# A change to a kernel

A Trainium2 kernel in Tile. Each change is traced through the code before it is run; then its result is given, and at the end why.

## The inputs

From the reference program:

~~~python
D_MODEL = 4096
BATCH = 1
SEQ = 256
DEPTH = 1
MIX_WIDTH = D_MODEL
ML_HEADS = 8
ML_DV = MIX_WIDTH // 2 // ML_HEADS
ML_DQK = ML_DV // 2
ML_WIDTH = ML_HEADS * ML_DV
ML_QK_WIDTH = ML_HEADS * ML_DQK
ML_CHUNK = 64
ML_CONV = 4
NSA_HEADS = 16
NSA_HD = (MIX_WIDTH - ML_WIDTH) // NSA_HEADS
NSA_GROUPS = 4
NSA_HPG = NSA_HEADS // NSA_GROUPS
NSA_WIDTH = NSA_HEADS * NSA_HD
NSA_KV_WIDTH = NSA_GROUPS * NSA_HD
CMP_STRIDE = 16
CMP_LEN = 2 * CMP_STRIDE
CMP_HIDDEN = 2 * NSA_HD
SEL_LEN = 64
SEL_TOPK = 16
SEL_QBLOCK = 64
WIN = 512
WIN_QBLOCK = 128
N_BRANCH = 3
REL_BUCKETS = 32
REL_MAX_DIST = 128
PLE_DIM = 256
EPS = 1e-6
NEG_INF = -1e30
FORCE_SCORE = 1e4
IN_SPLITS = (ML_QK_WIDTH, ML_QK_WIDTH, ML_WIDTH, ML_WIDTH, ML_WIDTH, ML_HEADS, ML_HEADS,
             NSA_WIDTH, NSA_KV_WIDTH, NSA_KV_WIDTH, NSA_KV_WIDTH, NSA_KV_WIDTH,
             NSA_KV_WIDTH, NSA_KV_WIDTH, NSA_HEADS * N_BRANCH, NSA_WIDTH)
IN_WIDTH = sum(IN_SPLITS)
_drawn_inputs = setup_inputs
def setup_inputs(seed: int = 0) -> dict:
    key = jax.random.key(seed)
    ks = jax.random.split(key, 20)
    L = DEPTH
    def nrm(k, shape, s):
        return s * jax.random.normal(k, shape, jnp.float32)
    return {
        'x': nrm(ks[0], (BATCH, SEQ, D_MODEL), 1.0),
        'p': nrm(ks[1], (DEPTH, BATCH, SEQ, PLE_DIM), 1.0),
        'norm_w': 1.0 + nrm(ks[2], (L, D_MODEL), 0.05),
        'w_in': nrm(ks[3], (L, D_MODEL, IN_WIDTH), D_MODEL ** -0.5),
        'ml_conv_w': nrm(ks[4], (L, ML_CONV, 2 * ML_QK_WIDTH), ML_CONV ** -0.5),
        'ml_i_bias': nrm(ks[5], (L, ML_HEADS), 0.1),
        'ml_f_bias': 3.0 + nrm(ks[6], (L, ML_HEADS), 0.5),
        'ml_head_norm_w': 1.0 + nrm(ks[7], (L, ML_HEADS, ML_DV), 0.05),
        'nsa_q_norm_w': 1.0 + nrm(ks[8], (L, NSA_HD), 0.05),
        'nsa_k_norm_w': 1.0 + nrm(ks[9], (L, N_BRANCH, NSA_HD), 0.05),
        'cmp_pe_k': nrm(ks[10], (L, CMP_LEN, NSA_HD), 0.1),
        'cmp_pe_v': nrm(ks[11], (L, CMP_LEN, NSA_HD), 0.1),
        'cmp_k_w1': nrm(ks[12], (L, CMP_LEN * NSA_HD, CMP_HIDDEN), (CMP_LEN * NSA_HD) ** -0.5),
        'cmp_k_w2': nrm(ks[13], (L, CMP_HIDDEN, NSA_HD), CMP_HIDDEN ** -0.5),
        'cmp_v_w1': nrm(ks[14], (L, CMP_LEN * NSA_HD, CMP_HIDDEN), (CMP_LEN * NSA_HD) ** -0.5),
        'cmp_v_w2': nrm(ks[15], (L, CMP_HIDDEN, NSA_HD), CMP_HIDDEN ** -0.5),
        'rel_bias': nrm(ks[16], (REL_BUCKETS, NSA_HEADS), 0.5),
        'w_out': nrm(ks[17], (L, MIX_WIDTH, D_MODEL), MIX_WIDTH ** -0.5),
        'ple_proj': nrm(ks[18], (L, PLE_DIM, D_MODEL), PLE_DIM ** -0.5),
        'ple_gate': nrm(ks[19], (L, D_MODEL, D_MODEL), D_MODEL ** -0.5),
    }
def setup_inputs(seed=0):
    import zlib
    import numpy as np
    out = dict(_drawn_inputs(seed))
    spreads = {}
    factors = {'ml_i_bias': 64.0,
     'ml_head_norm_w': 5.669,
     'nsa_q_norm_w': 8.0,
     'nsa_k_norm_w': 8.0,
     'cmp_pe_k': 8.0,
     'cmp_pe_v': 5.381,
     'rel_bias': 6.063}
    for name, (base, spread) in spreads.items():
        noise = np.random.default_rng([zlib.crc32(name.encode()), seed]).standard_normal(out[name].shape)
        drawn = base * np.exp(spread * noise) if base else spread * noise
        out[name] = __import__('jax').numpy.asarray(drawn.astype(out[name].dtype))
    for name, factor in factors.items():
        out[name] = (out[name] * factor).astype(out[name].dtype)
    return out
~~~

## The kernel

This version passes the check below.

~~~python
from collections import deque
from contextlib import ExitStack
import numpy as np
import concourse.bass as bass
import concourse.tile as tile
from concourse import mybir
from concourse._compat import with_exitstack
from concourse.masks import make_identity
F32 = mybir.dt.float32
F32R = mybir.dt.float32r
AF = mybir.ActivationFunctionType
OP = mybir.AluOpType
AX = mybir.AxisListType
S = 256
D = 4096
EPS = 1e-6
NEG = -1e30
NCMP = 15
HD = 128
COLS = {"kc": 10256, "vc": 10768, "ks": 11280, "vs": 11792, "kw": 12304, "vw": 12816}
COLS.update({f"nz{i}": 13376 + 512 * i for i in range(4)})
COLS.update({f"nq{i}": 8208 + 512 * i for i in range(4)})
COLS.update({f"mq{i}": 512 * i for i in range(2)})
COLS.update({f"mk{i}": 1024 + 512 * i for i in range(2)})
COLS.update({f"mv{i}": 2048 + 512 * i for i in range(4)})
COLS.update({f"mo{i}": 4096 + 512 * i for i in range(4)})
COLS.update({f"mz{i}": 6144 + 512 * i for i in range(4)})
ORDER = ["kc", "vc", "small", "ks", "kw", "vs", "vw",
         "nz0", "nq0", "nz1", "mz0", "nq1", "nz2", "mz1", "nq2", "nz3", "mz2", "nq3", "mz3",
         "mq0", "mk0", "mv0", "mv1", "mq1", "mk1", "mv2", "mv3", "mo0", "mo1", "mo2", "mo3"]
WIDE = [n for n in ORDER if n != "small"]
LOOK = 2
XN = (14, 17, 20, 23)
RAWB = 5
@with_exitstack
def hymba_block(ctx: ExitStack, tc: tile.TileContext, a, out: bass.AP):
    nc = tc.nc
    MM = nc.tensor.matmul
    cp = ctx.enter_context(tc.tile_pool(name="consts", bufs=1))
    wk = ctx.enter_context(tc.tile_pool(name="work", bufs=1))
    psp = ctx.enter_context(tc.tile_pool(name="psum", bufs=1, space=bass.MemoryType.PSUM))
    drp = ctx.enter_context(tc.tile_pool(name="dram", bufs=1, space=bass.MemoryType.DRAM))
    ctx.enter_context(tc.manual_schedule())
    def side(i, shape):
        return psp.tile(shape, F32, tag=f"sd{i}", name=f"sd{i}")
    def utile(shape):
        return wk.tile(shape, F32, tag="u", name="u", bufs=3)
    def sqtile(shape):
        return wk.tile(shape, F32, tag="sq", name="sq")
    def stile(shape):
        return wk.tile(shape, F32, tag="s", name="s", bufs=3)
    def pttile(shape):
        return wk.tile(shape, F32, tag="pt", name="pt", bufs=2)
    def small(shape, tag, bufs=2):
        return wk.tile(shape, F32, tag=tag, name=tag, bufs=bufs)
    def const(name, shape):
        t = cp.tile(shape, F32, name=name + "_c")
        nc.gpsimd.dma_start(t, a[name])
        return t
    nw = cp.tile([128, 32], F32, name="nw")
    nc.scalar.dma_start(nw, a["nw"])
    warm = utile([128, 512])
    nc.vector.memset(warm, 0.0)
    nc.scalar.activation(warm[:, 0:1], warm[:, 1:2], AF.Copy)
    wps = side(3, [128, 512])
    for _ in range(3):
        MM(wps, warm[:, 128:256], warm, start=True, stop=True)
    idn = cp.tile([128, 128], F32, name="idn")
    make_identity(nc, idn)
    epst = cp.tile([128, 1], F32, name="epst")
    nc.gpsimd.memset(epst, EPS)
    ones = cp.tile([8, 128], F32, name="ones")
    nc.gpsimd.memset(ones, 1.0)
    rel33 = cp.tile([33, 16], F32, name="rel33")
    nc.gpsimd.memset(rel33, NEG)
    nc.gpsimd.dma_start(rel33[0:32, :], a["rel"])
    oh = sqtile([33, 864])
    nc.gpsimd.dma_start(oh, a["onehot"])
    qnw = const("qnw", [128, 1])
    knw = const("knw", [128, 3])
    pe = const("pe", [128, 2, 32])
    gb = const("gbias", [8, 2])
    mask01 = const("mask01", [128, 2, NCMP])
    future = const("future", [128, 128])
    fold = const("fold", [128, 64])
    cwt = const("convw", [128, 16, 4])
    hnw = const("hnw", [128, 16])
    w2 = const("w2", [128, 4, 128])
    rt = cp.tile([128, 2], F32, name="rt")
    cw = cp.tile([128, 3], F32, name="cw")
    biasc = cp.tile([128, 23, 16], F32, name="biasc")
    nc.gpsimd.memset(biasc[:, 15:23], NEG)
    gi = cp.tile([128, 2, 64], F32, name="gi")
    sg = cp.tile([128, 2, 48], F32, name="sg")
    kct = cp.tile([128, 4, NCMP], F32, name="kct")
    vcmp = cp.tile([128, 4, 128], F32, name="vcmp")
    mrow = cp.tile([8, 256], F32, name="mrow")
    gt = cp.tile([128, 3, 8], F32, name="gt")
    em = cp.tile([128, 2, 8], F32, name="em")
    hss = cp.tile([128, 2, 8], F32, name="hss")
    rr = cp.tile([128, 2, 8], F32, name="rr")
    rext_d = drp.tile([16, 128, 384], F32, name="rext_d")
    fifo, urgent = deque(), deque()
    done = set()
    def step():
        for queue in (urgent, fifo):
            while queue:
                try:
                    next(queue[0])
                    return True
                except StopIteration:
                    queue.popleft()
        return False
    def require(flag):
        n = 0
        while flag not in done:
            n += 1
            assert step() and n < 10000, flag
    def rsqrt(dst, src, n):
        nc.scalar.activation(dst, src, AF.Sqrt, scale=1.0 / n, bias=epst[0:dst.shape[0]])
        nc.vector.reciprocal(dst, dst)
    def scaled(dst, ps, t, eng):
        if eng:
            nc.scalar.activation(dst, ps, AF.Copy, scale=rt[:, t:t + 1])
        else:
            nc.vector.tensor_scalar(dst, ps, rt[:, t:t + 1], None, op0=OP.mult)
    nat = [None] * 4
    def t_rms():
        ssq = small([128, 2, 4], "ssq")
        for j in range(4):
            while f"xn{j}" not in done:
                yield
            for t in range(2):
                nc.scalar.activation(nat[j][:, t], nat[j][:, t], AF.Square, accum_out=ssq[:, t, j:j + 1])
                yield
        ss = small([128, 2], "ss")
        nc.vector.tensor_reduce(ss, ssq, axis=AX.X, op=OP.add)
        yield
        rsqrt(rt, ss, D)
        yield
    def t_tables():
        nc.vector.tensor_scalar(cw, knw, qnw[:, 0:1], HD ** -0.5, op0=OP.mult, op1=OP.mult)
        p0 = side(0, [16, 384])
        MM(p0, rel33, oh[:, 0:384], start=True, stop=True)
        p1 = side(1, [128, 15, 16])
        for c in range(15):
            i0 = 384 + 128 - 16 * c - 31 + 255
            MM(p1[:, c, :], oh[:, i0:i0 + 128], rel33, start=True, stop=True)
            if c % 5 == 4:
                yield
        rext = stile([16, 384])
        nc.vector.tensor_copy(rext, p0)
        nc.gpsimd.dma_start(rext_d, rext[:, None, :].to_broadcast([16, 128, 384]))
        nc.vector.tensor_copy(biasc[:, 0:15], p1)
        yield
    def evac_u(ps, flag):
        u = utile([128, 2, 512])
        scaled(u[:, 0], ps[0], 0, True)
        scaled(u[:, 1], ps[1], 1, False)
        done.add(flag)
        return u
    def transposed(u, t):
        p = side(t, [128, 4, 128])
        for i in range(4):
            nc.tensor.transpose(p[:, i, :], u[:, t, i * 128:(i + 1) * 128], idn)
        return p
    held = {}
    def t_c(ps, flag, kv):
        u = evac_u(ps, flag)
        yield
        ct = wk.tile([128, 4, 256], F32, tag="qt", name="ct", bufs=2)
        held[f"c{kv}"] = ct
        pp = [transposed(u, 0), transposed(u, 1)]
        yield
        nc.scalar.activation(ct[:, :, 0:128], pp[0], AF.Copy)
        nc.vector.tensor_copy(ct[:, :, 128:256], pp[1])
        yield
    xq = [None] * 4
    def t_xp():
        for q in range(4):
            raw = utile([128, 8, 120])
            for kv in range(2):
                o = 16 * (q // 2)
                v = held[f"c{kv}"][:, :, o:o + 240].rearrange("p g (b l) -> p g b l", l=16)
                l0 = 8 * (q % 2)
                for g in range(4):
                    nc.vector.tensor_tensor(
                        raw[:, :, kv * 60 + g * 15:kv * 60 + (g + 1) * 15].rearrange("p l b -> p b l"),
                        v[:, g, :, l0:l0 + 8],
                        pe[:, kv, None, 8 * q:8 * q + 8].to_broadcast([128, 15, 8]), op=OP.add)
                yield
            xq[q] = wk.tile([128, 2, 8, 120], F32R, tag=f"nat{q}", name=f"xq{q}")
            nc.scalar.activation(xq[q][:, 0], raw, AF.Copy)
            nc.vector.tensor_sub(xq[q][:, 1], raw, xq[q][:, 0])
            done.add(f"xq{q}")
            yield
    def t_small(ps, flag):
        st = stile([128, 256])
        nc.vector.tensor_copy(st, ps[0][:, 0:256])
        done.add(flag)
        yield
        p = side(0, [128, 2, 64])
        for t in range(2):
            MM(p[:, t, :], st[:, t * 128:(t + 1) * 128], fold, start=True, stop=True)
        yield
        for t in range(2):
            scaled(gi[:, t], p[:, t], t, t == 0)
        yield
        nc.scalar.activation(sg, gi[:, :, 16:64], AF.Sigmoid)
        yield
        p = side(0, [8, 2, 256])
        for t in range(2):
            for k in range(2):
                nc.tensor.transpose(p[:, k, t * 128:(t + 1) * 128], gi[:, t, 8 * k:8 * k + 8], idn)
        yield
        rows = sqtile([8, 4, 256])
        li, xf, na, ft = (rows[:, k] for k in range(4))
        nc.scalar.activation(li, p[:, 0], AF.Identity, bias=gb[:, 0:1])
        nc.scalar.activation(xf, p[:, 1], AF.Identity, bias=gb[:, 1:2])
        nc.vector.scalar_tensor_tensor(na, xf, -1.0, xf, op0=OP.mult, op1=OP.min)
        nc.vector.tensor_scalar_min(xf, xf, 0.0)
        yield
        nc.scalar.activation(na, na, AF.Exp)
        nc.scalar.activation(na, na, AF.Ln, bias=1.0)
        yield
        nc.vector.tensor_sub(xf, xf, na)
        for t in range(2):
            c = slice(t * 128, (t + 1) * 128)
            nc.vector.tensor_tensor_scan(ft[:, c], ones, xf[:, c], 0.0, OP.mult, OP.add)
        yield
        nc.vector.tensor_sub(li, li, ft)
        nc.vector.tensor_tensor_scan(mrow[:, 0:128], li[:, 0:128], li[:, 0:128], 0.0, OP.max, OP.max)
        c0 = small([8, 1], "c0", 1)
        nc.vector.tensor_add(c0, ft[:, 127:128], mrow[:, 127:128])
        nc.vector.tensor_tensor_scan(mrow[:, 128:256], li[:, 128:256], li[:, 128:256], c0, OP.max, OP.max)
        yield
        gx = na[:, 0:128]
        nc.vector.tensor_scalar(gx, li[:, 0:128], ft[:, 127:128], None, op0=OP.add)
        nc.vector.tensor_add(ft, ft, mrow)
        yield
        p = side(1, [128, 5, 8])
        for i, src in enumerate((li[:, 0:128], gx, li[:, 128:256], ft[:, 0:128], ft[:, 128:256])):
            nc.tensor.transpose(p[:, i, :], src, idn[0:8, 0:8])
        yield
        nc.vector.tensor_copy(gt, p[:, 0:3, :])
        nc.scalar.activation(em, p[:, 3:5, :], AF.Exp, scale=-1.0)
        yield
    def normed(u):
        sq = sqtile([128, 8, 128])
        v = u.rearrange("p t (h d) -> p (t h) d", d=128)
        nc.scalar.activation(sq, v, AF.Square)
        yield
        ss = small([128, 8], "ss8")
        nc.vector.tensor_reduce(ss, sq, axis=AX.X, op=OP.add)
        yield
        nc.scalar.activation(ss, ss, AF.Sqrt, scale=1.0 / HD, bias=epst)
        yield
        nc.vector.reciprocal(ss, ss)
        nc.vector.tensor_tensor(v, v, ss[:, :, None].to_broadcast([128, 8, 128]), op=OP.mult)
        yield
    def t_k(ps, flag, br):
        u = evac_u(ps, flag)
        yield
        if br == 0:
            held["kT"] = wk.tile([128, 4, 2, 256], F32, tag="a", name="kT")
        kt = held["kT"]
        yield from normed(u)
        pp = [transposed(u, 0), transposed(u, 1)]
        yield
        nc.scalar.activation(kt[:, :, br, 0:128], pp[0], AF.Copy, scale=cw[:, br + 1:br + 2])
        nc.vector.tensor_scalar(kt[:, :, br, 128:256], pp[1], cw[:, br + 1:br + 2], None, op0=OP.mult)
        yield
    def t_v(ps, flag, br):
        if br == 0:
            held["v"] = wk.tile([128, 2, 2, 512], F32, tag="b", name="vsw")
        for t in range(2):
            scaled(held["v"][:, t, br], ps[t], t, t == 0)
        done.add(flag)
        yield
    def t_cmp(ps):
        hs = pttile([120, 512])
        nc.scalar.activation(hs, ps, AF.Silu)
        hp = sqtile([128, 2, 4, 128])
        nc.gpsimd.memset(hp, 0.0)
        yield
        p = side(0, [128, 4, 120])
        for c in range(4):
            nc.tensor.transpose(p[:, c, :], hs[:, c * 128:(c + 1) * 128], idn[0:120, 0:120])
        yield
        hk = stile([128, 2, 60])
        nc.vector.tensor_copy(hk, p[:, 0:2, 0:60])
        for h in range(4):
            for c in range(2):
                nc.vector.tensor_copy(hp[:, c, :, 32 * h:32 * h + NCMP],
                                      p[:, 2 + c, 60:120].rearrange("p (g b) -> p g b", b=NCMP))
            if h % 2:
                yield
        pk = side(1, [60, 128])
        pv = side(2, [128, 4, 128])
        for c in range(2):
            MM(pk, hk[:, c, :], w2[:, c, :], start=(c == 0), stop=(c == 1))
        for g in range(4):
            for c in range(2):
                MM(pv[:, g, :], hp[:, c, g, :], w2[:, 2 + c, :], start=(c == 0), stop=(c == 1))
        yield
        ss = small([128, 1], "ss1")
        kn = stile([60, 128])
        nc.scalar.activation(kn, pk, AF.Square, accum_out=ss[0:60])
        nc.scalar.activation(vcmp, pv, AF.Copy)
        yield
        rsqrt(ss[0:60], ss[0:60], HD)
        kn = stile([60, 128])
        nc.scalar.activation(kn, pk, AF.Copy, scale=ss[0:60, 0:1])
        yield
        p = side(3, [128, 60])
        nc.tensor.transpose(p, kn, idn[0:60, 0:60])
        yield
        nc.vector.tensor_scalar(kct, p.rearrange("p (g b) -> p g b", b=NCMP), cw[:, 0:1], None, op0=OP.mult)
        yield
    def t_nz(ps, flag, i):
        j = 2 + i // 2
        if i % 2 == 0:
            nat[j] = wk.tile([128, 2, 1024], F32, tag=f"nat{j}", name=f"y{j}")
        c = (i % 2) * 512
        for t in range(2):
            nc.scalar.activation(nat[j][:, t, c:c + 512], ps[t], AF.Silu, scale=rt[:, t:t + 1])
        done.add(flag)
        yield
    def t_nq(ps, flag, g):
        u = evac_u(ps, flag)
        yield
        yield from normed(u)
        pp = [transposed(u, 0), transposed(u, 1)]
        yield
        qt = wk.tile([128, 4, 256], F32, tag="qt", name="qt", bufs=2)
        nc.scalar.activation(qt[:, :, 0:128], pp[0], AF.Copy)
        nc.vector.tensor_copy(qt[:, :, 128:256], pp[1])
        tb = {}
        def load_tb(h):
            tb[h] = wk.tile([128, 256], F32, tag="tb", name="tb", bufs=3)
            nc.gpsimd.dma_start(tb[h], bass.AP(tensor=rext_d.tensor,
                                               offset=rext_d.offset + (4 * g + h) * 128 * 384 + 127,
                                               ap=[[383, 128], [1, 256]]))
        for h in range(2):
            load_tb(h)
        yield
        pc = side(0, [128, 8, NCMP])
        for t in range(2):
            for h in range(4):
                MM(pc[:, 4 * t + h, :], qt[:, h, t * 128:(t + 1) * 128], kct[:, g, :], start=True, stop=True)
        yield
        sc = small([128, 8, 32], "sc", 1)
        nc.gpsimd.memset(sc, 0.0)
        scv = sc[:, :, 0:NCMP]
        for t in range(2):
            nc.vector.tensor_tensor(scv[:, 4 * t:4 * t + 4], pc[:, 4 * t:4 * t + 4],
                                    biasc[:, 8 - 8 * t:23 - 8 * t, 4 * g:4 * g + 4].rearrange("p c h -> p h c"), op=OP.add)
        m8 = small([128, 8], "mx8")
        nc.vector.tensor_reduce(m8, scv, axis=AX.X, op=OP.max)
        nc.vector.tensor_tensor(scv, scv, m8[:, :, None].to_broadcast([128, 8, NCMP]), op=OP.subtract)
        yield
        nc.scalar.activation(scv, scv, AF.Exp)
        yield
        sm = small([128, 8], "sm8")
        nc.vector.tensor_reduce(sm, scv, axis=AX.X, op=OP.add)
        nc.vector.reciprocal(sm, sm)
        sg4 = sg.rearrange("p t (h b) -> p t h b", b=3)
        nc.vector.tensor_tensor(sm.rearrange("p (t h) -> p t h", t=2), sm.rearrange("p (t h) -> p t h", t=2),
                                sg4[:, :, 4 * g:4 * g + 4, 0], op=OP.mult)
        nc.vector.tensor_tensor(scv, scv, sm[:, :, None].to_broadcast([128, 8, NCMP]), op=OP.mult)
        for t in range(2):
            nc.vector.tensor_tensor(scv[:, 4 * t:4 * t + 4], scv[:, 4 * t:4 * t + 4],
                                    mask01[:, t, None, :].to_broadcast([128, 4, NCMP]), op=OP.mult)
        yield
        pp = side(1, [128, 2, 128])
        for t in range(2):
            nc.tensor.transpose(pp[:, t, :], sc[:, 4 * t:4 * t + 4, :].rearrange("p h c -> p (h c)"), idn)
        yield
        pct = small([128, 2, 128], "pct", 1)
        nc.vector.tensor_copy(pct, pp)
        o = [side(2, [128, 4, 128]), side(3, [128, 4, 128])]
        kt, v = held["kT"], held["v"]
        units = [(h, t) for h in range(4) for t in range(2)]
        sb, mx, sums, ptb, psd = {}, {}, {}, {}, {}
        def scores(i):
            h, t = units[i]
            n = 128 * (t + 1)
            psd[i] = side(0, [128, 2, n])
            MM(psd[i], qt[:, h, t * 128:(t + 1) * 128], kt[:, g, :, 0:n], start=True, stop=True)
            if t == 0 and h + 2 < 4:
                load_tb(h + 2)
        def bias_max(i):
            h, t = units[i]
            n = 128 * (t + 1)
            sb[i] = stile([128, 2, n])
            bias = tb[h] if t else tb[h][:, 128:256]
            nc.vector.tensor_tensor(sb[i], psd[i], bias[:, None, :].to_broadcast([128, 2, n]), op=OP.add)
            mx[i] = small([128, 2], "mx2", 3)
            nc.vector.tensor_reduce(mx[i], sb[i], axis=AX.X, op=OP.max, negate=True)
        def expo(i):
            sums[i] = small([128, 2], "sm2", 3)
            for b in range(2):
                nc.scalar.activation(sb[i][:, b], sb[i][:, b], AF.Exp, bias=mx[i][:, b:b + 1],
                                     accum_out=sums[i][:, b:b + 1])
        def coef(i):
            h, t = units[i]
            nc.vector.reciprocal(sums[i], sums[i])
            nc.vector.tensor_mul(sums[i], sums[i], sg4[:, t, 4 * g + h, 1:3])
        def scale(i):
            for b in range(2):
                nc.scalar.activation(sb[i][:, b], sb[i][:, b], AF.Copy, scale=sums[i][:, b:b + 1])
        def trans(i):
            h, t = units[i]
            psd[i] = side(1, [128, 2, t + 1, 128])
            for b in range(2):
                for s in range(t + 1):
                    nc.tensor.transpose(psd[i][:, b, s, :], sb[i][:, b, s * 128:(s + 1) * 128], idn)
        def copy_pt(i):
            h, t = units[i]
            ptb[i] = pttile([128, 2, t + 1, 128])
            nc.vector.tensor_copy(ptb[i], psd[i])
        def pv(i):
            h, t = units[i]
            MM(o[t][:, h, :], pct[32 * h:32 * h + NCMP, t, :], vcmp[32 * h:32 * h + NCMP, g, :],
               start=True, stop=False)
            for b in range(2):
                for s in range(t + 1):
                    MM(o[t][:, h, :], ptb[i][:, b, s, :], v[:, s, b, g * 128:(g + 1) * 128],
                       start=False, stop=(b == 1 and s == t))
        def at(f, i):
            if 0 <= i < 8:
                f(i)
        for i in range(11):
            at(scores, i)
            at(scale, i - 2)
            at(expo, i - 1)
            at(copy_pt, i - 3)
            yield
            at(coef, i - 1)
            at(bias_max, i)
            at(trans, i - 2)
            at(pv, i - 3)
            yield
        y = nat[2 + g // 2]
        for t in range(2):
            yc = y[:, t, (g % 2) * 512:(g % 2) * 512 + 512]
            nc.vector.tensor_tensor(yc, o[t].rearrange("p h d -> p (h d)"), yc, op=OP.mult)
        yield
    def t_mqk(ps, flag, k, j):
        u = evac_u(ps, flag)
        yield
        pp = [transposed(u, 0), transposed(u, 1)]
        c = utile([128, 4, 259])
        nc.gpsimd.memset(c[:, :, 0:3], 0.0)
        yield
        nc.scalar.activation(c[:, :, 3:131], pp[0], AF.Copy)
        nc.vector.tensor_copy(c[:, :, 131:259], pp[1])
        yield
        acc = sqtile([128, 4, 256])
        for h in range(4):
            w = cwt[:, 8 * k + 4 * j + h]
            nc.vector.tensor_scalar(acc[:, h], c[:, h, 0:256], w[:, 0:1], None, op0=OP.mult)
            for i in range(1, 4):
                nc.vector.scalar_tensor_tensor(acc[:, h], c[:, h, i:i + 256], w[:, i:i + 1], acc[:, h],
                                               op0=OP.mult, op1=OP.add)
            yield
        r = wk.tile([128, 4, 256], F32, tag="qt", name="mqk", bufs=2)
        nc.scalar.activation(r, acc, AF.Silu)
        held[f"m{k}"] = r
        yield
    def t_mv(ps, flag, j):
        if j % 2 == 0:
            held["mv"] = wk.tile([128, 2, 4, 257], F32, tag="b", name="mv")
            nc.gpsimd.memset(held["mv"][:, :, :, 256:257], 1.0)
        for t in range(2):
            scaled(held["mv"][:, t, 2 * (j % 2):2 * (j % 2) + 2, 0:256],
                   ps[t].rearrange("p (h d) -> p h d", d=256), t, t == 0)
        done.add(flag)
        yield
    def t_mlstm(j):
        q, k, v = held["m0"], held["m1"], held["mv"]
        for hl in range(4):
            h = 4 * j + hl
            mb = side(0, [128, 2, 128])
            MM(mb.rearrange("p a b -> p (a b)"), idn[0:8, h:h + 1].to_broadcast([8, 128]), mrow, start=True, stop=True)
            ps = side(1, [128, 3, 128])
            MM(ps[:, 0:2, :].rearrange("p a b -> p (a b)"), k[:, hl, 0:128], q[:, hl, :], start=True, stop=True)
            MM(ps[:, 2, :], k[:, hl, 128:256], q[:, hl, 128:256], start=True, stop=True)
            yield
            w = stile([128, 3, 128])
            tm = stile([128, 2, 128])
            nc.vector.tensor_tensor(tm, mb, future[:, None, :].to_broadcast([128, 2, 128]), op=OP.add)
            nc.scalar.activation(w[:, 1], mb[:, 1], AF.Exp, bias=gt[:, 1, h:h + 1], scale=-1.0)
            yield
            nc.scalar.activation(w[:, 0], tm[:, 0], AF.Exp, bias=gt[:, 0, h:h + 1], scale=-1.0)
            nc.scalar.activation(w[:, 2], tm[:, 1], AF.Exp, bias=gt[:, 2, h:h + 1], scale=-1.0)
            yield
            sc = pttile([128, 3, 128])
            nc.vector.scalar_tensor_tensor(sc, ps, 128 ** -0.5, w, op0=OP.mult, op1=OP.mult)
            yield
            n = [side(2, [128, 257]), side(3, [128, 257])]
            MM(n[0], sc[:, 0], v[:, 0, hl, :], start=True, stop=True)
            MM(n[1], sc[:, 1], v[:, 0, hl, :], start=True, stop=False)
            MM(n[1], sc[:, 2], v[:, 1, hl, :], start=False, stop=True)
            yield
            y = nat[h // 4]
            dn = small([128, 2], "dn")
            for t in range(2):
                den = n[t][:, 256:257]
                d = dn[:, t:t + 1]
                nc.vector.tensor_tensor(d, den, em[:, t, h:h + 1], op=OP.max)
                nc.vector.scalar_tensor_tensor(d, den, -1.0, d, op0=OP.mult, op1=OP.max)
            nc.vector.reciprocal(dn, dn)
            for t in range(2):
                yc = y[:, t, (h % 4) * 256:(h % 4) * 256 + 256]
                nc.vector.scalar_tensor_tensor(yc, n[t][:, 0:256], dn[:, t:t + 1], yc, op0=OP.mult, op1=OP.mult)
            yield
            jk = stile([128, 2, 256])
            for t in range(2):
                nc.scalar.activation(jk[:, t], n[t][:, 0:256], AF.Square, scale=dn[:, t:t + 1],
                                     accum_out=hss[:, t, h:h + 1])
            yield
        hs = slice(4 * j, 4 * j + 4)
        rsqrt(rr[:, :, hs], hss[:, :, hs], 256)
        yield
    def t_mz(ps, flag, j):
        if j % 2 == 0:
            nat[j // 2] = wk.tile([128, 2, 1024], F32, tag=f"nat{j // 2}", name=f"y{j // 2}")
        c = (j % 2) * 512
        for t in range(2):
            nc.scalar.activation(nat[j // 2][:, t, c:c + 512], ps[t], AF.Silu, scale=rt[:, t:t + 1])
        done.add(flag)
        yield
    def t_mo(ps, flag, j):
        u = utile([128, 2, 512])
        for t in range(2):
            nc.scalar.activation(u[:, t], ps[t], AF.Sigmoid, scale=rt[:, t:t + 1])
        done.add(flag)
        yield
        for t in range(2):
            for h in (2 * j, 2 * j + 1):
                yc = nat[h // 4][:, t, (h % 4) * 256:(h % 4) * 256 + 256]
                nc.vector.scalar_tensor_tensor(yc, yc, rr[:, t, h:h + 1], u[:, t, (h % 2) * 256:(h % 2) * 256 + 256],
                                               op0=OP.mult, op1=OP.mult)
        yield
    sh, sl = [None] * 8, [None] * 8
    def new_stat(c):
        sh[c] = wk.tile([128, 4, 256], F32R, tag=f"sh{c}", name=f"sh{c}")
        sl[c] = wk.tile([128, 4, 256], F32R, tag=f"sl{c}", name=f"sl{c}")
    def t_stat(chunks, weighted):
        def trans(c, col0, gate, flag):
            src, o = nat[col0 // 1024], col0 % 1024
            pp = [side(2 * (c % 2) + half, [128, 2, 256]) for half in range(2)]
            for i in range(4):
                for t in range(2):
                    k = o + i * 128
                    nc.tensor.transpose(pp[i // 2][:, i % 2, t * 128:(t + 1) * 128], src[:, t, k:k + 128], idn)
            return pp
        def split(pp, c, col0, gate, flag):
            new_stat(c)
            for half in range(2):
                p = pp[half]
                if col0 // 128 in weighted:
                    for i in range(2):
                        k = 2 * half + i
                        wc = hnw[:, col0 // 128 + k:col0 // 128 + k + 1]
                        nc.scalar.activation(sh[c][:, k], p[:, i], AF.Copy, scale=wc)
                        nc.vector.scalar_tensor_tensor(sl[c][:, k], p[:, i], wc, sh[c][:, k],
                                                       op0=OP.mult, op1=OP.subtract)
                else:
                    hs = slice(2 * half, 2 * half + 2)
                    nc.scalar.activation(sh[c][:, hs], p, AF.Copy)
                    nc.vector.tensor_sub(sl[c][:, hs], p, sh[c][:, hs])
            done.add(flag)
        last = None
        for ch in chunks:
            while ch[2] not in done:
                yield
            pp = trans(*ch)
            if last:
                split(*last)
            last = (pp, *ch)
            yield
        split(*last)
        yield
    units = []
    def gemm_unit(src, mm, pre=None, post=None, narrow=False):
        units.append(dict(src=src, mm=mm, pre=pre, post=post, narrow=narrow))
    ngroup = [0]
    evq = []
    def wide_group(name, w, stat_flag, post, marks=None, after=None):
        flag = f"ev_{name}"
        box = {}
        prev = evq[-2] if len(evq) >= 2 else None
        evq.append(flag)
        def start():
            if prev:
                require(prev)
            box["ps"] = [psp.tile([128, 512], F32, tag=f"mm{t}", name=f"mm{t}", bufs=2) for t in range(2)]
        for u in range(16):
            def mm(hi, lo, u=u):
                for j in range(2):
                    c, k = divmod(2 * u + j, 4)
                    first, last = (u == 0 and j == 0), (u == 15 and j == 1)
                    for s, m, st in ((sh, hi, first), (sl, hi, False)):
                        for t in range(2):
                            MM(box["ps"][t], s[c][:, k, t * 128:(t + 1) * 128], m[:, j, :], start=st, stop=False)
                    for t in range(2):
                        MM(box["ps"][t], sh[c][:, k, t * 128:(t + 1) * 128], lo[:, j, :], start=False, stop=last)
            def pre(u=u):
                if u == 0:
                    start()
                if stat_flag and u % 2 == 0:
                    require(f"{stat_flag}{u // 2}")
            def fin(u=u):
                if marks and u % 2:
                    done.add(f"{marks}{u // 2}")
                if u == 15:
                    post(box["ps"], flag)
            gemm_unit(w[u], mm, pre, fin)
            if after:
                after(u)
    def add(*gens):
        fifo.extend(gens)
    xraw = {}
    def split_x(k):
        c, kk = divmod(k, 4)
        if kk == 0:
            new_stat(c)
        x = xraw[c][:, kk]
        nc.scalar.activation(sh[c][:, kk], x, AF.Copy, scale=nw[:, k:k + 1])
        nc.vector.scalar_tensor_tensor(sl[c][:, kk], x, nw[:, k:k + 1], sh[c][:, kk],
                                       op0=OP.mult, op1=OP.subtract)
    def p1_post(name):
        kind, i = name[:2], name[2:]
        i = int(i) if i.isdigit() else 0
        def post(ps, flag):
            if name == "kc":
                add(t_c(ps, flag, 0))
            elif name == "vc":
                add(t_c(ps, flag, 1), t_xp())
            elif name in ("ks", "kw"):
                add(t_k(ps, flag, int(name == "kw")))
            elif name in ("vs", "vw"):
                add(t_v(ps, flag, int(name == "vw")))
            elif kind == "nz":
                urgent.append(t_nz(ps, flag, i))
            elif kind == "nq":
                add(t_nq(ps, flag, i))
            elif kind in ("mq", "mk"):
                add(t_mqk(ps, flag, int(kind == "mk"), i))
            elif kind == "mv":
                add(t_mv(ps, flag, i))
                if i % 2:
                    add(t_mlstm(i // 2))
            elif kind == "mz":
                urgent.append(t_mz(ps, flag, i))
            elif kind == "mo":
                add(t_mo(ps, flag, i))
                ch = [(c, (c * 512 + 2048) % 4096, f"p1_{c}", f"y{c}") for c in range(8)]
                if i == 2:
                    add(t_stat(ch[:7], range(16)))
                if i == 3:
                    add(t_stat(ch[7:], range(16)))
        return post
    def small_group():
        flag = "ev_small"
        box = {}
        prev = evq[-2]
        evq.append(flag)
        def pre():
            require(prev)
            box["ps"] = [psp.tile([128, 512], F32, tag=f"mm{t}", name=f"mm{t}", bufs=2) for t in range(2)]
        for u in range(4):
            def mm(hi, lo, u=u):
                for j in range(8):
                    c, k = divmod(8 * u + j, 4)
                    MM(box["ps"][0][:, 0:256], hi[:, j], sh[c][:, k], start=(u == 0 and j == 0), stop=False,
                       skip_group_check=True)
                    MM(box["ps"][0][0:64, 0:256], hi[:, j, 0:64], sl[c][:, k], start=False, stop=(u == 3 and j == 7),
                       skip_group_check=True)
            gemm_unit(a["w_small"][u], mm, pre if u == 0 else None,
                      (lambda: add(t_small(box["ps"], flag))) if u == 3 else None, narrow=True)
    cbox = {}
    def cmp_unit(u):
        def pre():
            if u == 0:
                cbox["ps"] = side(3, [120, 512])
            if u % 4 == 0:
                require(f"xq{u // 4}")
        def mm(hi, lo):
            o = cbox["ps"]
            for j in range(2):
                l = 2 * u + j
                x = xq[l // 8]
                MM(o, x[:, 0, l % 8, :], hi[:, j, :], start=(l == 0), stop=False)
                MM(o, x[:, 1, l % 8, :], hi[:, j, :], start=False, stop=False)
                MM(o, x[:, 0, l % 8, :], lo[:, j, :], start=False, stop=(l == 31))
        gemm_unit(a["w1"][u], mm, pre, (lambda: add(t_cmp(cbox["ps"]))) if u == 15 else None)
    for name in ORDER:
        if name == "small":
            small_group()
        else:
            wide_group(name, a["w_in"][WIDE.index(name)], None, p1_post(name),
                       marks="p1_" if name == ORDER[-1] else None,
                       after=cmp_unit if name == "vw" else None)
    start2 = len(units)
    def load_x(n):
        held[f"x{n}"] = utile([128, 2, 512])
        nc.gpsimd.dma_start(held[f"x{n}"], a["x"][:, n * 512:(n + 1) * 512].rearrange("(t p) c -> p t c", p=128))
    def t_x1(ps, flag, n):
        if n % 2 == 0:
            nat[n // 2] = wk.tile([128, 2, 1024], F32, tag=f"nat{n // 2}", name=f"x1_{n // 2}")
        for t in range(2):
            nc.vector.tensor_add(nat[n // 2][:, t, (n % 2) * 512:(n % 2) * 512 + 512], ps[t], held[f"x{n}"][:, t])
        done.add(flag)
        if n + 2 < 8:
            load_x(n + 2)
        yield
    def p2_post(n):
        def post(ps, flag):
            add(t_x1(ps, flag, n))
            ch = [(c, c * 512, f"p2_{c}", f"r{c}") for c in range(8)]
            if n == 6:
                add(t_stat(ch[:7], ()))
            if n == 7:
                add(t_stat(ch[7:], ()))
        return post
    for n in range(8):
        wide_group(f"o{n}", a["w_out"][n], "y" if n == 0 else None, p2_post(n), marks="p2_" if n == 7 else None)
    pbox = {}
    def proj_unit(n):
        def mm(hi, lo):
            ps = [side(2 * (n % 2) + t, [128, 512]) for t in range(2)]
            ph, pl = held["ph"], held["pl"]
            for t in range(2):
                tk = slice(t * 128, (t + 1) * 128)
                for j in range(2):
                    MM(ps[t], ph[:, j, tk], hi[:, j, :], start=(j == 0), stop=False)
                    MM(ps[t], pl[:, j, tk], hi[:, j, :], start=False, stop=False)
                    MM(ps[t], ph[:, j, tk], lo[:, j, :], start=False, stop=(j == 1))
            pbox[n] = ps
        gemm_unit(a["ple_proj"][n], mm, (lambda: require("r7")) if n == 0 else None)
    def t_p():
        pr = pttile([128, 2, 256])
        nc.gpsimd.dma_start(pr, a["p"])
        yield
        ph = wk.tile([128, 2, 256], F32R, tag="a", name="ph")
        pl = wk.tile([128, 2, 256], F32R, tag="b", name="pl")
        nc.scalar.activation(ph, pr, AF.Copy)
        nc.vector.tensor_sub(pl, pr, ph)
        held["ph"], held["pl"] = ph, pl
        yield
    def t_out(ps, flag, n):
        u = utile([128, 2, 512])
        for t in range(2):
            nc.scalar.activation(u[:, t], ps[t], AF.Sigmoid)
        done.add(flag)
        if n < 7:
            yield
        for t in range(2):
            nc.vector.tensor_tensor(u[:, t], u[:, t], pbox[n][t], op=OP.mult)
            nc.vector.tensor_add(u[:, t], u[:, t], nat[n // 2][:, t, (n % 2) * 512:(n % 2) * 512 + 512])
            (nc.gpsimd if n < 7 else nc.sync).dma_start(out[t * 128:(t + 1) * 128, n * 512:(n + 1) * 512], u[:, t])
            if n < 7:
                yield
    for n in range(8):
        wide_group(f"g{n}", a["ple_gate"][n], "r" if n == 0 else None,
                   lambda ps, flag, n=n: add(t_out(ps, flag, n)), after=lambda u, n=n: proj_unit(n) if u == 7 else None)
    raws, splits = {}, {}
    def load(n):
        if n < 16:
            c, k = n // 2, 2 * (n % 2)
            if k == 0:
                xraw[c] = utile([128, 4, 256])
            nc.sync.dma_start(xraw[c][:, k:k + 2], a["xt"][c, :, k:k + 2])
        raws[n] = wk.tile([128, 8, 64] if units[n]["narrow"] else [128, 2, 512], F32, tag="raw", name="raw", bufs=RAWB)
        if n == 0:
            for j in range(2):
                nc.sync.dma_start(raws[n][:, j], units[n]["src"][:, j])
        else:
            nc.sync.dma_start(raws[n], units[n]["src"])
        if n in XN:
            j = XN.index(n)
            nat[j] = wk.tile([128, 2, 1024], F32, tag=f"nat{j}", name=f"xn{j}")
            nc.sync.dma_start(nat[j], a["x"][:, j * 1024:(j + 1) * 1024].rearrange("(t p) c -> p t c", p=128))
    def split(n):
        r = raws.pop(n)
        if n == 0:
            hi = wk.tile([128, 2, 512], F32R, tag="whi", name="whi", bufs=LOOK + 1)
            lo = wk.tile([128, 2, 512], F32R, tag="wlo", name="wlo", bufs=LOOK + 1)
            for j in range(2):
                split_x(j)
                nc.scalar.activation(hi[:, j], r[:, j], AF.Copy)
                nc.vector.tensor_sub(lo[:, j], r[:, j], hi[:, j])
            splits[n] = (hi, lo)
            return
        if n < 16:
            split_x(2 * n)
            split_x(2 * n + 1)
        if n - 1 in XN:
            done.add(f"xn{XN.index(n - 1)}")
        if units[n]["narrow"]:
            hl = wk.tile([128, 8, 128], F32R, tag="whi", name="whl", bufs=LOOK + 1)
            nc.scalar.activation(hl[:, :, 0:64], r, AF.Copy)
            nc.vector.tensor_sub(hl[:, :, 64:128], r, hl[:, :, 0:64])
            splits[n] = (hl, None)
            return
        hi = wk.tile([128, 2, 512], F32R, tag="whi", name="whi", bufs=LOOK + 1)
        lo = wk.tile([128, 2, 512], F32R, tag="wlo", name="wlo", bufs=LOOK + 1)
        nc.scalar.activation(hi, r, AF.Copy)
        nc.vector.tensor_sub(lo, r, hi)
        splits[n] = (hi, lo)
    N = len(units)
    nload = 0
    while nload < RAWB:
        load(nload)
        nload += 1
    add(t_tables(), t_rms())
    for n in range(LOOK):
        split(n)
        load(nload)
        nload += 1
    for n in range(N):
        if n + LOOK < N:
            split(n + LOOK)
        if nload < N:
            load(nload)
            nload += 1
        if n == start2 + 4:
            add(t_p())
            load_x(0)
            load_x(1)
        un = units[n]
        if un["pre"]:
            un["pre"]()
        un["mm"](*splits.pop(n))
        if un["post"]:
            un["post"]()
        if n >= 3:
            step()
    while step():
        pass
def _bucket(dist):
    n = np.maximum(dist, 0)
    nf = np.maximum(n, 1).astype(np.float32)
    large = 16 + (np.log(nf / np.float32(16)) / np.float32(np.log(8.0)) * np.float32(16)).astype(np.int32)
    return np.where(n < 16, n, np.minimum(large, 31))
def _onehot():
    d = np.concatenate([255 - np.arange(384), np.arange(480) - 255])
    o = np.zeros((33, d.size), np.float32)
    o[np.where(d < 0, 32, _bucket(d)), np.arange(d.size)] = 1.0
    return o
def _blocks(w, cols, roll=0):
    k = w.shape[0]
    o = np.empty((len(cols), k // 256, 128, 2, 512), w.dtype)
    for g, c in enumerate(cols):
        b = w[:, c:c + 512]
        if roll:
            b = np.concatenate([b[roll:], b[:roll]])
        o[g] = b.reshape(k // 256, 2, 128, 512).transpose(0, 2, 1, 3)
    return o
def _layout(i):
    x = i["x"][0]
    w_in = i["w_in"][0]
    wide = [512 * n for n in range(8)]
    c = np.ascontiguousarray
    t = np.arange(256)[:, None]
    valid = (t >= 16 * np.arange(NCMP)[None] + 31).astype(np.float32)
    ar = {
        "x": c(x),
        "xt": c(x.T.reshape(8, 4, 128, 256).transpose(0, 2, 1, 3)),
        "w_in": _blocks(w_in, [COLS[n] for n in WIDE]),
        "w_out": _blocks(i["w_out"][0], wide, 2048),
        "ple_gate": _blocks(i["ple_gate"][0], wide),
        "ple_proj": _blocks(i["ple_proj"][0], wide)[:, 0],
        "p": c(i["p"][0, 0].T.reshape(2, 128, 256).transpose(1, 0, 2)),
        "w_small": c(np.concatenate([w_in[:, 8192:8208], w_in[:, 13328:13376]], 1)
                     .reshape(4, 8, 128, 64).transpose(0, 2, 1, 3)),
        "w1": c(np.concatenate([i["cmp_k_w1"][0], i["cmp_v_w1"][0]], 1)
                .reshape(16, 2, 128, 512).transpose(0, 2, 1, 3)),
        "w2": c(np.concatenate([i["cmp_k_w2"][0], i["cmp_v_w2"][0]], 0).reshape(4, 128, 128).transpose(1, 0, 2)),
        "nw": c(i["norm_w"][0].reshape(32, 128).T),
        "rel": c(i["rel_bias"]),
        "onehot": _onehot(),
        "qnw": c(i["nsa_q_norm_w"][0].reshape(128, 1)),
        "knw": c(i["nsa_k_norm_w"][0].T),
        "pe": c(np.stack([i["cmp_pe_k"][0].T, i["cmp_pe_v"][0].T], 1)),
        "gbias": c(np.stack([i["ml_i_bias"][0], i["ml_f_bias"][0]], 1)),
        "mask01": c(valid.reshape(2, 128, NCMP).transpose(1, 0, 2)),
        "future": np.where(np.arange(128)[:, None] > np.arange(128)[None], np.float32(-NEG), np.float32(0)),
        "fold": np.concatenate([np.eye(64, dtype=np.float32)] * 2),
        "convw": c(i["ml_conv_w"][0].reshape(4, 16, 128).transpose(2, 1, 0)),
        "hnw": c(i["ml_head_norm_w"][0].reshape(16, 128).T),
    }
    return ar
def kernel(**inputs):
    import concourse.bacc as _bacc
    from concourse.bass_utils import run_bass_kernel_spmd as _run
    arrays = _layout({n: np.asarray(v) for n, v in inputs.items()})
    nc = _bacc.Bacc("TRN2", target_bir_lowering=False, num_devices=1)
    args = {n: nc.dram_tensor(f"in_{n}", v.shape, mybir.dt.from_np(v.dtype), kind="ExternalInput").ap()
            for n, v in arrays.items()}
    out = nc.dram_tensor("out_x", (S, D), F32, kind="ExternalOutput").ap()
    with tile.TileContext(nc) as tc:
        hymba_block(tc, args, out)
    r = _run(nc, [{f"in_{n}": v for n, v in arrays.items()}], core_ids=[0])
    return r.results[0]["out_x"].reshape(1, S, D)
~~~

## The check

Each version is built for the chip and then run in the instruction-level simulator with its race detector on. The run must end, and the outputs must be finite and agree with the reference within bounds. A version can fail by a data race, a semaphore race, a deadlock, NaN or inf, wrong values, a read of memory that it has not written, or a refusal by the build. The simulator fills memory that was never written with NaN and refuses most reads of bytes that still belong to an earlier tile. Tile gives a tile its slot at its first write; tiles of one tag take their slots in the order in which the code first writes them, while other ready work may be reordered; a deadlock over slots is found when the kernel is built. The race detector takes semaphore waits and drains, with what follows from them, as order. Queue order serves between TensorE's matmuls and transposes, except in the row-tile case below; on another engine it does not order a compute instruction's write after an earlier compute instruction's read, whatever the distance. It also counts as data races, when nothing orders them, two engines on one PSUM bank and 32-partition quadrant, reads included; two matmuls from different row tiles of one tiling mode into one bank and quadrant; and two Pool instructions in which different Q7 cores both read or both write the same 16 partitions, the cores being counted from each operand's start partition. A wait on an engine's compute instruction covers its earlier compute instructions. Most reads of SBUF or PSUM bytes last written under another tensor's name are refused, padding included.

## Change 1, to the kernel above

~~~diff
--- before.py
+++ after.py
@@ -30,7 +30,7 @@
          "mq0", "mk0", "mv0", "mv1", "mq1", "mk1", "mv2", "mv3", "mo0", "mo1", "mo2", "mo3"]
 WIDE = [n for n in ORDER if n != "small"]
 LOOK = 2
-XN = (14, 17, 20, 23)
+XN = (16, 19, 22, 25)
 RAWB = 5
 @with_exitstack
 def hymba_block(ctx: ExitStack, tc: tile.TileContext, a, out: bass.AP):
@@ -74,8 +74,6 @@
     rel33 = cp.tile([33, 16], F32, name="rel33")
     nc.gpsimd.memset(rel33, NEG)
     nc.gpsimd.dma_start(rel33[0:32, :], a["rel"])
-    oh = sqtile([33, 864])
-    nc.gpsimd.dma_start(oh, a["onehot"])
     qnw = const("qnw", [128, 1])
     knw = const("knw", [128, 3])
     pe = const("pe", [128, 2, 32])
@@ -139,6 +137,10 @@
         rsqrt(rt, ss, D)
         yield
     def t_tables():
+        oh = sqtile([33, 864])
+        nc.gpsimd.dma_start(oh, a["onehot"])
+        for _ in range(4):
+            yield
         nc.vector.tensor_scalar(cw, knw, qnw[:, 0:1], HD ** -0.5, op0=OP.mult, op1=OP.mult)
         p0 = side(0, [16, 384])
         MM(p0, rel33, oh[:, 0:384], start=True, stop=True)
@@ -598,7 +600,15 @@
                 require(prev)
             box["ps"] = [psp.tile([128, 512], F32, tag=f"mm{t}", name=f"mm{t}", bufs=2) for t in range(2)]
         for u in range(16):
+            def mm_end(hi, lo):
+                for t in range(2):
+                    for j in range(2):
+                        for n, (s, m) in enumerate(((sh, hi), (sl, hi), (sh, lo))):
+                            MM(box["ps"][t], s[7][:, 2 + j, t * 128:(t + 1) * 128], m[:, j, :], start=False,
+                               stop=(j == 1 and n == 2))
             def mm(hi, lo, u=u):
+                if u == 15 and name == "g7":
+                    return mm_end(hi, lo)
                 for j in range(2):
                     c, k = divmod(2 * u + j, 4)
                     first, last = (u == 0 and j == 0), (u == 15 and j == 1)
@@ -641,6 +651,8 @@
                 add(t_c(ps, flag, 1), t_xp())
             elif name in ("ks", "kw"):
                 add(t_k(ps, flag, int(name == "kw")))
+                if name == "kw":
+                    add(t_tables())
             elif name in ("vs", "vw"):
                 add(t_v(ps, flag, int(name == "vw")))
             elif kind == "nz":
@@ -675,10 +687,8 @@
             def mm(hi, lo, u=u):
                 for j in range(8):
                     c, k = divmod(8 * u + j, 4)
-                    MM(box["ps"][0][:, 0:256], hi[:, j], sh[c][:, k], start=(u == 0 and j == 0), stop=False,
-                       skip_group_check=True)
-                    MM(box["ps"][0][0:64, 0:256], hi[:, j, 0:64], sl[c][:, k], start=False, stop=(u == 3 and j == 7),
-                       skip_group_check=True)
+                    MM(box["ps"][0][:, 0:256], hi[:, j], sh[c][:, k], start=(u == 0 and j == 0), stop=False)
+                    MM(box["ps"][0][:, 0:256], hi[:, j], sl[c][:, k], start=False, stop=(u == 3 and j == 7))
             gemm_unit(a["w_small"][u], mm, pre if u == 0 else None,
                       (lambda: add(t_small(box["ps"], flag))) if u == 3 else None, narrow=True)
     cbox = {}
@@ -753,17 +763,24 @@
         yield
     def t_out(ps, flag, n):
         u = utile([128, 2, 512])
+        if n == 7:
+            for t in range(2):
+                for c in (slice(0, 256), slice(256, 512)):
+                    nc.scalar.activation(u[:, t, c], ps[t][:, c], AF.Sigmoid)
+                    nc.vector.tensor_tensor(u[:, t, c], u[:, t, c], pbox[n][t][:, c], op=OP.mult)
+                    nc.vector.tensor_add(u[:, t, c], u[:, t, c], nat[3][:, t, 512 + c.start:512 + c.stop])
+                nc.sync.dma_start(out[t * 128:(t + 1) * 128, n * 512:(n + 1) * 512], u[:, t])
+            done.add(flag)
+            return
         for t in range(2):
             nc.scalar.activation(u[:, t], ps[t], AF.Sigmoid)
         done.add(flag)
-        if n < 7:
-            yield
+        yield
         for t in range(2):
             nc.vector.tensor_tensor(u[:, t], u[:, t], pbox[n][t], op=OP.mult)
             nc.vector.tensor_add(u[:, t], u[:, t], nat[n // 2][:, t, (n % 2) * 512:(n % 2) * 512 + 512])
-            (nc.gpsimd if n < 7 else nc.sync).dma_start(out[t * 128:(t + 1) * 128, n * 512:(n + 1) * 512], u[:, t])
-            if n < 7:
-                yield
+            nc.gpsimd.dma_start(out[t * 128:(t + 1) * 128, n * 512:(n + 1) * 512], u[:, t])
+            yield
     for n in range(8):
         wide_group(f"g{n}", a["ple_gate"][n], "r" if n == 0 else None,
                    lambda ps, flag, n=n: add(t_out(ps, flag, n)), after=lambda u, n=n: proj_unit(n) if u == 7 else None)
@@ -816,7 +833,7 @@
     while nload < RAWB:
         load(nload)
         nload += 1
-    add(t_tables(), t_rms())
+    add(t_rms())
     for n in range(LOOK):
         split(n)
         load(nload)
~~~

### Trace

**Step 1. Hunks in order.**
- `XN` moves from (14, 17, 20, 23) to (16, 19, 22, 25). This shifts the loads into tags `nat0..3` and the flags `xn0..3`.
- `oh` (tag `sq`, one buffer, [33, 864]) and its gpsimd DMA leave the prologue.
- The same two lines enter `t_tables`, followed by four bare yields.
- `wide_group` gains `mm_end`, used for `name == "g7"` and `u == 15`. It touches banks mm0/mm1, `sh[7]` and `sl[7]`.
- `p1_post` adds `t_tables()` to the fifo after `t_k` of `kw`.
- `small_group`: the second matmul widens from `hi[:, j, 0:64]` to `hi[:, j]`, and `skip_group_check` goes.
- `t_out`: n = 7 gets its own half-width path. The others drop the `n < 7` tests.
- The startup `add(t_tables(), t_rms())` becomes `add(t_rms())`.

**Step 2. Does the later XN starve `t_rms` or a `require`?** Seven loads precede the main loop, so iteration n issues `load(n + 7)`, and `load(25)` comes at iteration 18. `split(n + 2)` marks `xn{j}` when n + 1 is in XN. So xn0 is marked at iteration 15, xn1 at 18, xn2 at 21 and xn3 at 24.

`t_rms` is now the fifo head. It spends iterations 3 to 14 yielding, then runs its squares at 15/16, 18/19, 21/22 and 24/25. The reduce falls at 26 and `rsqrt` at 27. At 28 the generator ends and `t_c` of kc runs `evac_u`, which adds `ev_kc`. The first demand is `require(prev)` in `small_group` at unit 32, where prev is `ev_kc`. It is already done, with four iterations to spare. The next, `ev_vc` for ks at unit 36, is met when `t_c` of vc evacuates at 31. No assertion fires and no cycle forms here.

**Step 3. Are the `nat` slots still free?** `nat[j]` is first written as xn{j} and is next taken by `xq{j}` in `t_xp`. That generator enters the fifo at unit 31, behind `t_rms`, whose squares are the last users of xn. The order in each tag is unchanged.

**Step 4. The widened small matmul.** `hl` is [128, 8, 128] with hi in columns 0:64 and lo in 64:128. The stationary `hi[:, j]` is 128 by 128 F32R, and the moving `sl[c][:, k]` is 128 by 256 F32R. The output `[:, 0:256]` is 1 KiB in one bank. Rows 64:128 now also receive lo times sl, and `fold` adds them to rows 0:64. That is a tiny extra correction term, with the right sign.

The start falls on u = 0, j = 0, and every later write covers the same columns and quadrants. The PSUM page of the Trainium skill says the first flagged matmul clears its bank and quadrants and the rest accumulate, so this group is sound. With one region opened and closed consistently, nothing visible needs the skipped check.

**Step 5. `mm_end`.** The original at u = 15 has 2u + j = 30 and 31, so `divmod` by 4 gives c = 7 with k = 2 and 3. `mm_end` uses `s[7][:, 2 + j, ...]`, the same chunks. The products are sh·hi, sl·hi and sh·lo, the same three. All have `start=False`, and stop is set on the last of each t. Only the order between banks mm0 and mm1 changes. This agrees with the original sum.

**Step 6. `t_out` at n = 7.** `nat[n // 2]` is `nat[3]` and `(n % 2) * 512` is 512, so `512 + c.start` is right for both halves. Two column halves of `ps[t]` are read by the scalar engine, while the vector engine reads `pbox[7][t]`, a tile in a side bank. Those are different banks. Each `u[:, t]` is complete before its sync DMA in dataflow, and Tile tracks that. The `return` before a later `yield` leaves the function a generator. The path stands.

**Step 7. Lifetime of `oh`.** In `t_tables` the `sq` slot is taken after the `normed` of `t_k` kw has finished. The next `sqtile` is the one in `t_cmp`, added after the vw group and so behind `t_tables` in the fifo. `rel33` is a constant. The results `biasc` and `rext_d` are first read in `t_nq`, whose first entry is nq0, later again. Those two products arrive in time.

**Step 8. What else does `t_tables` write?** Besides `biasc` and `rext_d` its body holds

`nc.vector.tensor_scalar(cw, knw, qnw[:, 0:1], HD ** -0.5, ...)`.

No other line writes `cw`. The allocation `cw = cp.tile([128, 3], F32, name="cw")` fills nothing. Its readers are `t_k`, with `scale=cw[:, br + 1:br + 2]` on the scalar engine and the same slice on the vector engine, and `t_cmp`, with `cw[:, 0:1]`. Is the write traced before the first of these?

**Step 9. Order by hand.** Units run kc 0–15, vc 16–31, small 32–35, ks 36–51, kw 52–67. At unit 51 the post appends `t_k(ps, flag, 0)`. At unit 67 it appends `t_k(ps, flag, 1)` and directly after it `t_tables()`.

`step()` drains `fifo` strictly from the head, popping only on `StopIteration`. `urgent` receives only `t_nz` and `t_mz`, so nothing lets `t_tables` overtake. Both `t_k` generators therefore run to their end, emitting

`nc.scalar.activation(kt[:, :, br, 0:128], pp[0], AF.Copy, scale=cw[:, br + 1:br + 2])`

and the vector twin, for br = 0 and br = 1, before `t_tables` is even started. Its first entry then does the DMA and a yield, with the `cw` write only after four yields.

In the old order `t_tables` was the first fifo entry at startup, so `cw` was written long before. Here, as traced, the read of `cw` has no earlier write. Tile's dependency tracking can only order the later write after the reads. It cannot supply the value.

**Step 10. Which form does it take?** `cw` has no slot until its first write, and no other bytes carry that name. The read by `t_k` of ks is thus of memory never written. If the bytes are reached, the fill is NaN, which would spread into `kT`, the scores and the output. That is a consequence of the same read, and the read comes first.

**Step 11. Weighing.** The other hunks close in steps 2 to 7. The moved `t_tables` leaves `cw` unwritten when the ks keys are scaled, on every schedule. The forecast is a read of never-written memory, met first at `scale=cw[:, 1:2]` in `t_k` for ks. NaN in an output is the less likely label for the same fault, and a builder complaint about an unwritten tile is another.

Verdict before the run: it reads memory that it has not written, or goes out of bounds (chance of passing: 3 in 100).

### Result

The version read memory that it had not written, or went out of bounds.

~~~text
RuntimeError: Attempt to read data for sbuf tensor cw_110 (id: 23) accessed memory that's uninitialized
~~~

## Trying a fix

Steps 8 to 10 already found this fault. The tensor `cw_110` in the message is the tile named `cw`, whose only write sits in the moved `t_tables`. A repair has to trace that write before `t_k` of ks; the prologue already holds both inputs, `knw` and `qnw`.

~~~diff
--- before.py
+++ after.py
@@ -87,4 +87,5 @@
     rt = cp.tile([128, 2], F32, name="rt")
     cw = cp.tile([128, 3], F32, name="cw")
+    nc.vector.tensor_scalar(cw, knw, qnw[:, 0:1], HD ** -0.5, op0=OP.mult, op1=OP.mult)
     biasc = cp.tile([128, 23, 16], F32, name="biasc")
     nc.gpsimd.memset(biasc[:, 15:23], NEG)
@@ -142,5 +143,4 @@
         for _ in range(4):
             yield
-        nc.vector.tensor_scalar(cw, knw, qnw[:, 0:1], HD ** -0.5, op0=OP.mult, op1=OP.mult)
         p0 = side(0, [16, 384])
         MM(p0, rel33, oh[:, 0:384], start=True, stop=True)
~~~

All three columns of `cw` are now written once in the prologue, ahead of both `t_k` generators and `t_cmp`. The vector queue waits there only for the two constant DMAs, which depend on no vector result, so no cycle arises. `biasc` and `rext_d` still come from `t_tables`, ahead of the first `t_nq`. No tile or byte is added. The remaining risk is a fault in another hunk that the early stop hid, such as the widened small matmul or the late `oh` slot. Chance of passing: 90 in 100.

The patched version passed the check.

The run confirms that the patched version passes; it was not run on a chip. The patch cures the fault: `cw` holds its factors before any reader. It gives up the deferral of this one line, so later vector work queues behind the wait for `qnw` and `knw`; the load of `oh` and the writes of `biasc[:, 0:15]` and `rext_d` stay deferred. The start of `t_k` under `br == 0` would serve too. The other hunks passed together and none is proven alone.

## Why change 1 failed

The check's text supplies the deciding rule: a version fails by a read of memory that it has not written. Tile can order a later write after earlier reads, but it cannot move the value forward.

The code settles harm on a chip as well (not run): the ks and kw keys would be scaled by whatever bytes the tile held.

The trace in hindsight. The forecast was right, and steps 8 and 9 decided it: the moved body also carries a write that earlier queue entries need.

The patched version keeps the new `XN`, the wider small matmul without `skip_group_check`, `mm_end` and the n = 7 path. Its pass agrees with steps 2 to 7, though it tests those hunks only together. The pass settles Step 4's view that nothing needs the skipped check, for this run in the simulator. The trace named no second fault, and the run showed none.

To carry over. When a generator is queued later, list every tile its body writes, not just the ones the move is about, and check that every read of each tile still comes after its write in the order in which the code issues them, whether the reader is a queued generator or not.
